# A change to a kernel

A Trainium2 kernel in raw Bass. Each change is traced through the code before it is run; then its result is given, and at the end why.

## The inputs

From the reference program:

~~~python
D_MODEL = 1024
BATCH = 1
SEQ = 128
DEPTH = 1
DEC_BATCH = 1
DEC_SEQ = 512
PAST_LEN = 128
GRID_W = 64
N_FOURIER_GROUPS = 4
FOURIER_GROUP_DIM = 128
D_FOURIER = N_FOURIER_GROUPS * FOURIER_GROUP_DIM
RWKV_HEAD_DIM = 64
D_RWKV = D_MODEL
N_RWKV_HEADS = D_RWKV // RWKV_HEAD_DIM
LORA_W = 64
LORA_A = 64
LORA_G = 128
N_DIR = 2
SHORT_CONV = 3
GN_EPS = 64e-5
N_EXPERTS = 16
CAPACITY_FACTOR = 2
D_EXPERT = 2048
LN_EPS = 1e-5
DEEPNORM_ALPHA = (2.0 * DEPTH) ** 0.25
DEEPNORM_BETA = (8.0 * DEPTH) ** -0.25
IN_WIDTHS = (D_FOURIER, 3 * D_RWKV, N_DIR * LORA_W, N_DIR * LORA_A, LORA_G, D_MODEL, D_MODEL)
D_IN = sum(IN_WIDTHS)
SPLIT_POINTS = tuple(sum(IN_WIDTHS[:i + 1]) for i in range(len(IN_WIDTHS) - 1))
kernel_name = "fnet_rwkv7_ec_moe_diffusion_step"
_drawn_inputs = setup_inputs
def setup_inputs(seed: int = 0) -> dict:
    key = jax.random.key(seed)
    ks = iter(jax.random.split(key, 40))
    nrm = lambda shape, s: jax.random.normal(next(ks), shape, jnp.float32) * s
    D, R, H, N, E, L = D_MODEL, D_RWKV, N_RWKV_HEADS, RWKV_HEAD_DIM, N_EXPERTS, DEPTH
    conv_center = jnp.zeros((SHORT_CONV, 1), jnp.float32).at[SHORT_CONV // 2].set(1.0)
    return {
        "x_prompt": nrm((BATCH, SEQ, D), 1.0),
        "x_sample": nrm((DEC_BATCH, DEC_SEQ, D), 1.0),
        "state_fwd": nrm((DEC_BATCH, L, H, N, N), 0.5),
        "state_bwd": nrm((DEC_BATCH, L, H, N, N), 0.5),
        "c": nrm((DEC_BATCH, D), 1.0),
        "c_ctx": nrm((D,), 1.0),
        "w_ada": nrm((L, D, 6 * D), 0.5 * D ** -0.5),
        "b_ada": nrm((L, 6 * D), 0.02),
        "w_in": nrm((L, D, D_IN), D ** -0.5),
        "conv_w": conv_center + nrm((L, SHORT_CONV, 3 * R), 0.2),
        "w_decay0": jax.random.uniform(next(ks), (L, N_DIR, R), jnp.float32, -6.0, -1.0),
        "w_decay_up": nrm((L, N_DIR, LORA_W, R), 0.1 * LORA_W ** -0.5),
        "a0": nrm((L, N_DIR, R), 0.1),
        "a_up": nrm((L, N_DIR, LORA_A, R), 0.1 * LORA_A ** -0.5),
        "g_up": nrm((L, LORA_G, R), LORA_G ** -0.5),
        "k_k": 0.85 + nrm((L, R), 0.05),
        "k_a": 1.0 + nrm((L, R), 0.05),
        "r_k": nrm((L, H, N), 0.1),
        "gn_g": 1.0 + nrm((L, R), 0.05),
        "gn_b": nrm((L, R), 0.02),
        "w_fo": nrm((L, D_FOURIER, D), D_FOURIER ** -0.5),
        "w_ro": nrm((L, R, D), R ** -0.5),
        "w_out": nrm((L, D, D), DEEPNORM_BETA * D ** -0.5),
        "ln1_g": 1.0 + nrm((L, D), 0.05),
        "ln1_b": nrm((L, D), 0.02),
        "w_router": nrm((L, D, E), D ** -0.5),
        "w_e1": nrm((L, E, D, D_EXPERT), D ** -0.5),
        "w_e3": nrm((L, E, D, D_EXPERT), D ** -0.5),
        "w_e2": nrm((L, E, D_EXPERT, D), DEEPNORM_BETA * D_EXPERT ** -0.5),
        "ln2_g": 1.0 + nrm((L, D), 0.05),
        "ln2_b": nrm((L, D), 0.02),
    }
def setup_inputs(seed=0):
    import zlib
    import numpy as np
    out = dict(_drawn_inputs(seed))
    spreads = {}
    factors = {'state_fwd': 8.0,
     'state_bwd': 8.0,
     'w_decay_up': 7.616,
     'gn_g': 27.6,
     'gn_b': 64.0,
     'ln1_b': 2.833,
     'ln2_b': 2.772}
    for name, (base, spread) in spreads.items():
        noise = np.random.default_rng([zlib.crc32(name.encode()), seed]).standard_normal(out[name].shape)
        drawn = base * np.exp(spread * noise) if base else spread * noise
        out[name] = __import__('jax').numpy.asarray(drawn.astype(out[name].dtype))
    for name, factor in factors.items():
        out[name] = (out[name] * factor).astype(out[name].dtype)
    return out
~~~

## The kernel

This version passes the check below. Parts that the changes do not touch are left out, as marked.

~~~python
from contextlib import ExitStack
import numpy as np
import concourse.bass as bass
from concourse import mybir
F32, F32R, BF16 = mybir.dt.float32, mybir.dt.float32r, mybir.dt.bfloat16
ALU = mybir.AluOpType
ACT = mybir.ActivationFunctionType
P = 128
DM = 1024
KD = DM // P
LAT, CTX = 512, 128
TOK = LAT + CTX
NT = TOK // P
CT = NT - 1
HD = 64
# ... lines 16 to 18 left out
NE = 16
DE = 2048
CAP_L, CAP_C = 2 * LAT // NE, 2 * CTX // NE
CAP = CAP_L + CAP_C
# ... lines 23 to 25 left out
DECAY = float(np.exp(-0.5))
# ... lines 27 to 31 left out
def shape_constants():
# ... lines 33 to 53 left out
    cl, sl = dft(LAT)
# ... lines 55 to 57 left out
    c["iota_slot"] = np.tile(np.arange(1, CAP + 1, dtype=np.float32), (P, 1))
    c["tok_id"] = (np.arange(P)[:, None] + P * np.arange(NT)[None, :]).astype(np.float32)
    return c
# ... lines 61 to 66 stand in the diff
    NCH = len(CHUNKS)
    TILES = [(ch, c) for ch, (_, n) in enumerate(CHUNKS) for c in range(n)]
    END = [sum(n for _, n in CHUNKS[:ch + 1]) for ch in range(NCH)]
    T_LORA, T_RKV, T_GATE, T_ALL = FG, FG + 3, FG + 3 + 3 * KD, len(TILES)
# ... lines 71 to 74 left out
    with ExitStack() as ctx:
        sb = lambda n, s, dt=F32: ctx.enter_context(nc.sbuf_tensor(n, s, dt))
        sem = lambda n: ctx.enter_context(nc.semaphore(n))
# ... lines 78 to 87 left out
        cT = sb("condT", [P, KD, 2])
        w_ada = [sb(f"w_ada{j}", [P, KD, RW]) for j in range(2)]
        bias, mod, modT = sb("b_ada_sb", [P, NR, CW]), sb("mod_sb", [P, NR - 2, CW]), sb("modT", [P, 2, KD, 2])
        conv_rows, conv = sb("conv_rows", [9 * KD, P]), sb("conv_sb", [P, 9 * KD])
        ob = [sb(f"projected{q}", [P, TOK]) for q in range(4)]
        late = w_ada[0][:, :, :].rearrange("p k n -> p (k n)")
        dlat = late[:, 0:2 * CT * LAT].rearrange("p (m t n) -> p m t n", m=2, t=CT)
        dch, dctx = [late[:, (2 * CT + a) * LAT:(2 * CT + a) * LAT + 2 * P] for a in range(2)]
        x_flat = x[:, :, :].rearrange("p t n -> p (t n)")
        z = x_flat[:, 0:4 * NT * P].rearrange("p (s t n) -> p s t n", s=2, t=NT)
        uT = x_flat[:, 4 * NT * P:4 * NT * P + FG * TOK].rearrange("p (g n) -> p g n", g=FG)
# ... lines 99 to 110 stand in the diff
        s_raw, s_hi, s_lo = [sem(f"s_w_in{j}") for j in range(3)], sem("s_w_in_hi"), sem("s_w_in_lo")
        s_pr, s_mid, s_byv, s_bya = sem("s_product"), sem("s_middle_tap"), sem("s_evicted_dve"), sem("s_evicted_act")
# ... lines 113 to 115 left out
        wa_view = d["w_ada"][0].rearrange("(k p) n -> p k n", p=P)
# ... lines 117 to 120 left out
            else:
                eng.wait_ge(s_bya, c + 1 - FG if c < T_RKV else c + 1 - FG - 3 * KD)
# ... lines 123 to 129 stand in the diff
            def store(c):
                evicted(sp, c)
                q = (c - T_RKV) % 4
                n, i = divmod(c - T_RKV, KD) if c < T_GATE else divmod(c - T_GATE, KD)
                dst = d["rkv"][i, n] if c < T_GATE else d["gates"][i, n]
                sp.dma_start(dst, ob[q][:, :]).then_inc(s_ob[q], 16)
            sp.dma_start(cond[0:1, :], d["c"]).then_inc(s_cond, 16)
# ... lines 137 to 151 stand in the diff
                sp.wait_ge(s_mm, r - 1)
                load_ada(r)
            for ch in range(NCH):
# ... lines 155 to 157 left out
                for c in range(END[ch] - CHUNKS[ch][1], END[ch]):
                    if c >= T_RKV:
                        store(c)
                    if c - 2 in MOD_AT:
                        r = MOD_AT[c - 2]
                        sp.wait_ge(s_mm, r + 1)
# ... lines 164 to 170 left out
                    if c - 4 in MOD_AT and MOD_AT[c - 4] == NR - 1:
                        sp.wait_ge(s_mod, NR)
                        for a in range(CP):
                            for j in range(2):
                                dst = d["mod"].rearrange("a (r c n) -> a c r n", c=CP, n=CW)[j, a:a + 1, 2:NR, :]
                                sp.dma_start(dst, mod[32 * a + j:32 * a + j + 1, :, :]).then_inc(s_out, 16)
# ... lines 177 to 180 left out
            sp.wait_ge(s_out, 16 * 2 * CP)
# ... lines 182 to 184 left out
        def modulated(eng, k):
            for c0, c1, j in ((0, LAT, 0), (LAT, TOK, 1)):
                src, dst = wide[k % 3][:, c0:c1], h_raw[:, k, c0:c1]
                if k % 2 == 0:
                    ins = eng.tensor_scalar(dst, src, modT[:, 1, k, j:j + 1], modT[:, 0, k, j:j + 1], ALU.mult, ALU.add)
                else:
                    ins = eng.activation(dst, src, ACT.Identity, scale=modT[:, 1, k, j:j + 1], bias=modT[:, 0, k, j:j + 1])
            return ins
        @block.vector
        def _(v):
# ... lines 195 to 197 left out
            v.tensor_copy(cT[:, :, :], ps_small[:, 0:2 * KD].rearrange("p (k c) -> p k c", c=2))
            v.tensor_copy(conv[:, :], ps_small[:, 128:128 + 9 * KD]).then_inc(s_ct, 1)
            v.wait_ge(s_bias, 16 * 2 * CP)
            def biased(r):
                v.wait_ge(s_mm, r + 1)
# ... lines 203 to 209 stand in the diff
                v.wait_ge(s_hi, ch + 1)
                v.tensor_tensor(w_lo[ch % 3][:, :, 0:n * P], raw[ch % 3][:, :, 0:n * P], w_hi[ch % 2][:, :, 0:n * P], ALU.subtract).then_inc(s_lo, 1)
# ... lines 212 to 214 left out
            def tap(c, shift):
                src, dst, n = wide[c % 2], ob[(c - T_RKV) % 4], c - T_RKV
                col = (1 - shift) * 3 * KD + n
                for s0, s1 in ((max(0, -shift), HALF), (HALF, LAT - max(0, shift)), (LAT + max(0, -shift), TOK - max(0, shift))):
                    o = s0 if s0 < HALF else 512 + s0 - HALF
                    ins = v.scalar_tensor_tensor(dst[:, s0 + shift:s1 + shift], src[:, o:o + s1 - s0], conv[:, col:col + 1],
# ... lines 221 to 225 left out
            turned = ps_small[:, 64:64 + 4 * KD].rearrange("p (m k c) -> p m k c", m=2, c=2)
            v.tensor_copy(modT[:, 0, :, :], turned[:, 0, :, :])
            v.tensor_scalar(modT[:, 1, :, :], turned[:, 1, :, :], 1.0, None, ALU.add).then_inc(s_mt, 1)
# ... lines 229 to 240 left out
            for c in range(T_ALL):
# ... lines 242 to 254 left out
                if c in DFT2_AT:
# ... lines 256 to 258 left out
                    v.tensor_copy(fT[:, g, LAT:TOK], ps_fctx).then_inc(s_fs, 1)
        @block.tensor
        def _(pe):
            def turn_x(k):
                if k >= 3:
                    pe.wait_ge(s_ht[(k - 3) % 2], (k - 3) // 2 + 1)
                for t in range(NT):
                    if k == 0:
                        pe.wait_ge(s_x[t], 16)
# ... lines 268 to 279 stand in the diff
                ch, at = TILES[c]
# ... lines 281 to 283 left out
                for k in range(KD):
                    if c == 0:
                        pe.wait_ge(s_hlo, k + 1)
                    cols = slice(at * P, (at + 1) * P)
# ... lines 288 to 312 left out
            pe.transpose(ps_small[:, 128:128 + 9 * KD], conv_rows[:, :], ident[0:9 * KD, 0:9 * KD])
            pe.wait_ge(s_act, 1)
# ... lines 315 to 322 stand in the diff
            pe.wait_ge(s_mod, 2)
            for m in range(2):
                for k in range(KD):
# ... lines 326 to 332 stand in the diff
            for c in range(T_ALL):
# ... lines 334 to 336 left out
                if c in DFT1_AT:
                    if c == min(DFT1_AT):
                        pe.wait_ge(s_dft, 64)
                        pe.wait_ge(s_mod, NR)
# ... lines 341 to 344 left out
        def _(act):
            def high(ch):
# ... lines 347 to 349 left out
                    act.wait_ge(s_pr, END[ch - 2])
# ... lines 351 to 356 stand in the diff
                if k % 2:
# ... lines 358 to 390 left out
def scan_phase(nc, d, ident, lora, spare):
    NG, NPROB = NT, 4
    ORDER = [0, 3, 1, 2, 4]
    POS = {g: n for n, g in enumerate(ORDER)}
    GROUPS, CHUNKS, BANKS = ((0, 2), (2, 4), (4, 5)), (slice(0, 4, 3), slice(1, 3, 1), slice(4, 5, 1)), ((0, 1), (2, 3), (4, 5))
# ... lines 396 to 400 left out
    HALVES = (slice(0, HD), slice(HD, P))
# ... lines 402 to 409 left out
    with ExitStack() as ctx:
        sb = lambda n, s, dt=F32: ctx.enter_context(nc.sbuf_tensor(n, s, dt))
        sem = lambda n: ctx.enter_context(nc.semaphore(n))
# ... lines 413 to 424 left out
        AR = [[sb(f"AR{m}{n}", [P, NT, 2, P]) for n in range(2)] for m in range(2)]
        K = [sb(f"K{n}", [P, TOK]) for n in range(2)]
        B = [sb(f"B{n}", [P, TOK]) for n in range(2)]
# ... lines 428 to 432 left out
        TT, M = [spare[:, n * NG * NPROB * P:(n + 1) * NG * NPROB * P].rearrange("p (g q n) -> p g q n", g=NG, q=NPROB)
# ... lines 434 to 441 left out
        F = [ctx.enter_context(nc.psum_tensor(f"ps_scan{n}", [P, 1024], F32)) for n in range(4)]
# ... lines 443 to 448 left out
        ps_of = lambda bk, b, n=NPROB: bk[:, 0:(GROUPS[b][1] - GROUPS[b][0]) * n * HD].rearrange("p (c q n) -> p c q n", q=n, n=HD)
        U = lambda dr, c: M[:, c, 2 * dr, :]
        Sp = lambda dr, c: Sfirst[dr][:, :] if c == latent(dr, 0) else M[:, c, 2 * dr + 1, :]
        wide = ((0, LAT), (LAT, TOK))
        s_const, s_masks, s_parps, s_clear = sem("s_scan_const"), sem("s_masks"), sem("s_par_ps"), sem("s_states_clear")
        s_rkv, s_wup, s_wg, s_stin = sem("s_rkv"), sem("s_w_up"), sem("s_w_g"), sem("s_state_in")
        s_turn, s_kk, s_pe_turn = sem("s_turn"), sem("s_kk"), sem("s_pe_turn")
# ... lines 456 to 472 left out
        rows = [("w_decay0", 0, 16), ("a0", 16, 16), ("k_k", 32, 8), ("k_a", 40, 8), ("r_k", 48, 8), ("gn_g", 56, 8), ("gn_b", 64, 8)]
# ... lines 474 to 485 left out
        def _(sp):
# ... lines 487 to 498 left out
            def await_(signal, value):
                sp.wait_ge(signal, value)
                sp.sem_inc(s_turn, 1)
# ... lines 502 to 505 left out
            def loads(i, first=False):
                if not first:
                    await_(s_job, NJ * (i - 1) + JOBS.index(J_ST) + 1)
                sp.dma_start(w_dec[:, :], d["w_decay_up"][0].rearrange("e r c -> (e r) c")[:, bass.ts(i, P)]).then_inc(s_wup, 16)
                sp.dma_start(w_rate[:, :], d["a_up"][0].rearrange("e r c -> (e r) c")[:, bass.ts(i, P)]).then_inc(s_wup, 16)
# ... lines 511 to 514 left out
            def load_gate(i):
                sp.dma_start(w_g[:, :], d["g_up"][0][:, bass.ts(i, P)]).then_inc(s_wg, 16)
# ... lines 517 to 925 left out
        def _(v):
# ... lines 927 to 965 left out
            def operands(i, m, dr, which):
                for n in which:
                    e = (e1, e2)[(3 * dr + n) % 2]
                    v.wait_ge(s_e, 6 * i + 3 * dr + n + 1)
                    if n == 0:
                        ins = v.tensor_tensor(AR[m][dr][:, :, 1, :], r.rearrange("p (t n) -> p t n", t=NT), chunks(e), ALU.mult)
                    elif n == 1:
                        ins = v.scalar_tensor_tensor(AR[m][dr][:, :, 0, :], chunks(kk), -1.0, chunks(e), ALU.mult, ALU.mult)
                    else:
                        v.tensor_tensor(K[dr][:, :], K[dr][:, :], e[:, :], ALU.mult)
                        ins = v.tensor_tensor(B[dr][:, :], rate[dr][:, :], e[:, :], ALU.mult)
                    ins.then_inc(s_eu, 1)
# ... lines 978 to 1012 left out
            def norm(n, i, m):
                if n == 0:
                    v.wait_ge(s_mu, i + 1)
                    v.scalar_tensor_tensor(y, ps[:, 0:TOK], -1.0 / HD, y, ALU.mult, ALU.add).then_inc(s_yc, 1)
# ... lines 1017 to 1041 left out
            def state(i, m, n):
                for dr in range(2):
# ... lines 1044 to 1046 left out
                    for h in range(2):
                        hs = slice(h * HD, (h + 1) * HD)
                        src, e = b_chain(dr, c)[hs, 2 * P + h * HD:2 * P + (h + 1) * HD], eT[m][hs, dr, 0, c:c + 1]
                        if c == CT:
                            ins = v.tensor_scalar(Sctx[dr][hs, hs], src, e, None, ALU.mult)
                        else:
                            v.scalar_tensor_tensor(S[m][dr][hs, hs], src, e, S[m][dr][hs, hs], ALU.mult, ALU.add)
                    if c == CT:
                        ins.then_inc(s_s, 1)
# ... lines 1056 to 1058 left out
            def body(i, m, first, last):
# ... lines 1060 to 1065 left out
                for rd in range(TOP):
                    for b in range(NGR):
# ... lines 1068 to 1072 left out
                        if rd < TOP - 1:
                            v.wait_ge(s_dtt, i * NS + n + 1)
                            if rd < TOP - 2:
                                v.tensor_tensor(wide_of(TD, b), wide_of(TD, b), ps_of(b_z(b), b), ALU.add).then_inc(s_tt, 1)
                            else:
                                for hs in HALVES:
                                    ins = v.tensor_tensor(TT[hs, CHUNKS[b], :, hs], wide_of(TD, b)[hs], ps_of(b_z(b), b)[hs], ALU.add)
                                ins.then_inc(s_tt, 1)
                            v.wait_ge(s_dt, i * ND + n + 1)
                            v.tensor_tensor(wide_of(T, b), wide_of(T, b), ps_of(b_dt(b), b), ALU.add).then_inc(s_t, 1)
                for n in CHAIN[:-1]:
                    state(i, m, n)
            for n in range(NSLOT):
                front(n, 0, 0)
# ... lines 1087 to 1093 stand in the diff
        sb = lambda n, s: ctx.enter_context(nc.sbuf_tensor(n, s, F32))
        sem = lambda n: ctx.enter_context(nc.semaphore(n))
        fT, ygT = sb("fourierT", [P, FG, TOK]), sb("ygT", [P, KD, TOK])
        PARTS = ((FG, fT), (KD, ygT))
        w = [[sb(f"w_merge{j}_{n}", [P, kt, P]) for n, (kt, _) in enumerate(PARTS)] for j in range(2)]
# ... lines 1099 to 1108 left out
        sm, logit = sb("softmax_stats", [P, 3, NT]), sb("logit_sb", [P, NT, NE])
# ... lines 1110 to 1112 left out
        F = [ctx.enter_context(nc.psum_tensor(f"ps_merge{n}", [P, 1024], F32)) for n in range(4)]
        s_w, s_wo, s_vec, s_x = [sem("s_w_merge0"), sem("s_w_merge1")], sem("s_w_out"), sem("s_vec"), sem("s_x_again")
        s_mm, s_mt, s_gate = sem("s_merge_mm"), sem("s_mergedT"), [sem("s_gate_sb0"), sem("s_gate_sb1")]
        s_o, s_osb, s_st, s_sd, s_x1 = sem("s_out_mm"), sem("s_mix_added"), sem("s_ln1_var"), sem("s_ln1_std"), sem("s_x1")
        s_h2t, s_h2s, s_lg, s_mx, s_ex, s_af = (sem("s_h2_tr"), sem("s_h2T"), sem("s_logits"), sem("s_logit_max"),
                                                sem("s_exp_logits"), sem("s_aff_tok"))
        s_xn, s_x1f = sem("s_normed"), sem("s_x1_final")
        s_at, s_pos, s_pt, s_h2 = sem("s_aff_tr"), sem("s_slots"), sem("s_slots_tr"), sem("s_h2")
# ... lines 1121 to 1124 left out
        def _(sp):
# ... lines 1126 to 1138 left out
            for t in range(NT):
                src = d["x_sample"][0, t * P:(t + 1) * P, :] if t < CT else d["x_prompt"][0]
                sp.dma_start(x1[:, t, :], src).then_inc(s_x, 16)
# ... lines 1142 to 1147 stand in the diff
                for j in range(2):
                    sp.wait_ge(s_mm, 4 * i + 2 * j - 2)
# ... lines 1150 to 1152 left out
            for t in range(NT):
# ... lines 1154 to 1156 left out
                sp.dma_start(d["x1"][t * P:(t + 1) * P, :], x1[:, t, :]).then_inc(s_x1, 16)
            sp.wait_ge(s_x1, 2 * 16 * NT)
        @block.scalar
        def _(act):
            def turned(t):
                act.wait_ge(s_h2t, t + 1)
# ... lines 1163 to 1178 stand in the diff
                g_.wait_ge(s_xn, t + 1)
                g_.tensor_scalar(x1[:, t, :], x1[:, t, :], mv[:, t, 0:1], mv[:, t, 3:4], ALU.subtract, ALU.mult)
                g_.drain()
                g_.tensor_tensor(x1[:, t, :], x1[:, t, :], lng[:, :], ALU.mult)
                g_.drain()
                g_.tensor_tensor(x1[:, t, :], x1[:, t, :], lnb[:, :], ALU.add).then_inc(s_x1f, 1)
        @block.tensor
        def _(pe):
            with pe.Fori(0, KD // 2) as i:
                for j in range(2):
                    pe.wait_ge(s_w[j], 32 * i + 32)
                    pe.wait_ge(s_mt, 2 * i + j + 1)
                    for n, (kt, x) in enumerate(PARTS):
                        if j == 0:
                            pe.wait_ge(s_in[n], 16)
                        for c0, c1 in ((0, LAT), (LAT, TOK)):
                            for k in range(kt):
                                last = pe.matmul(F[2 * j + n][:, c0:c1], w[j][n][:, k, :], x[:, k, c0:c1], start=(k == 0), stop=(k == kt - 1))
# ... lines 1197 to 1210 stand in the diff
                    pe.wait_ge(s_h2s, t)
                for k in range(KD):
                    last = pe.transpose(F[0][:, k * P:(k + 1) * P], h2[:, t, k * P:(k + 1) * P], ident[:, :])
                last.then_inc(s_h2t, 1)
            def logits(t):
                pe.wait_ge(s_h2s, t + 1)
# ... lines 1217 to 1240 stand in the diff
            last.then_inc(s_pt, 1)
        @block.vector
        def _(v):
            v.sem_inc(s_mt, 2)
            with v.Fori(0, KD // 2) as i:
                for j in range(2):
                    v.wait_ge(s_gate[j], 16 * i + 16)
                    for n in range(2):
                        v.wait_ge(s_mm, 4 * i + 2 * j + n + 1)
                        v.tensor_tensor(gate[j][:, n, :], gate[j][:, n, :], F[2 * j + n][:, 0:TOK], ALU.mult)
# ... lines 1251 to 1257 stand in the diff
                v.drain()
                v.tensor_tensor(h2[:, 0, :], sc2[j][:, :], lnb[:, :], ALU.mult)
                v.drain()
                v.tensor_tensor(sh2[j][:, :], sh2[j][:, :], h2[:, 0, :], ALU.add)
# ... lines 1262 to 1268 stand in the diff
                v.tensor_tensor(y, F[2 + t % 2][:, :], g1b[j][:, :], ALU.mult).then_inc(s_osb, 1)
                v.drain()
                v.scalar_tensor_tensor(x1[:, t, :], x1[:, t, :], ALPHA, y, ALU.mult, ALU.add)
                v.drain()
                for n in range(2):
                    v.bn_stats(stats[:, n, :], x1[:, t, n * 512:(n + 1) * 512])
# ... lines 1275 to 1277 left out
                v.tensor_scalar(mv[:, t, 2:3], mv[:, t, 1:2], LN_EPS, None, ALU.add).then_inc(s_st, 1)
# ... lines 1279 to 1282 left out
                v.scalar_tensor_tensor(y, y, mv[:, t, 3:4], sh2[j][:, :], ALU.mult, ALU.add).then_inc(s_h2, 1)
            lg = F[1][:, 0:NT * NE].rearrange("p (t e) -> p t e", t=NT)
            def softmax(n):
                ts = SETS[n]
# ... lines 1287 to 1291 left out
                v.tensor_tensor(logit[:, ts, :], lg[:, ts, :], per(0), ALU.subtract).then_inc(s_mx, 1)
                v.wait_ge(s_ex, n + 1)
                v.tensor_reduce(sm[:, 1, ts], logit[:, ts, :], mybir.AxisListType.X, ALU.add)
                v.drain()
                v.reciprocal(sm[:, 2, ts], sm[:, 1, ts])
                v.drain()
                v.tensor_tensor(affT[:, ts, :], logit[:, ts, :], per(2), ALU.mult).then_inc(s_af, 1)
            def choose(c0, c1, rounds):
                for _ in range(rounds):
                    v.max(top8[:, :], work[:, c0:c1])
# ... lines 1302 to 1314 stand in the diff
            choose(LAT, TOK, CAP_C // 8)
            v.tensor_scalar(mask[:, :], work[:, :], 0.0, None, ALU.is_lt)
            v.drain()
            for c0, c1 in ((0, LAT), (LAT, TOK)):
                v.tensor_tensor_scan(pos[:, c0:c1], ones[:, c0:c1], mask[:, c0:c1], float(CAP_L if c0 else 0), ALU.mult, ALU.add)
            v.drain()
# ... lines 1321 to 1327 stand in the diff
    NBUF, STEP, ROUND = 8, 6, 24
    W1, W3, W2 = range(3)
    A, B = slice(0, CAP_L), slice(CAP_L, CAP)
    GRP = [slice(32 * g, 32 * g + CAP_C) for g in range(4)]
    UP, DOWN = slice(HD, P), slice(0, HD)
    with ExitStack() as ctx:
# ... lines 1334 to 1340 stand in the diff
        slot_tok = [sb(f"slot_tok{j}", [CAP, 1], mybir.dt.uint32) for j in range(2)]
        row = [sb(f"row_out{j}", [CAP, 1], mybir.dt.uint32) for j in range(2)]
        xg = [t[0:CAP, :] for t in spare]
        gt, gN = [[sb(f"{n}{j}", [CAP, 2]) for j in range(2)] for n in ("gate_slot", "gate_slot_next")]
        g2row = sb("gate2_slot", [CAP, DM])
        sg, sgB = sb("sigmoid_lat", [P, FH]), sb("sigmoid_ctx", [P, 512])
        hid, hidB = sb("hidden", [CAP, FH]), sb("hidden_ctx", [HD, 512])
        hT = sb("hiddenT", [P, FK, CAP])
        ye = [sb(f"ye{j}", [CAP, DM]) for j in range(2)]
        psA = ctx.enter_context(nc.psum_tensor("ps_h_lat", [P, FH], F32))
        psB = ctx.enter_context(nc.psum_tensor("ps_h_ctx", [P, 512], F32))
        psT = ctx.enter_context(nc.psum_tensor("ps_t", [P, 1024], F32))
        psY = ctx.enter_context(nc.psum_tensor("ps_y_lat", [P, 512], F32))
# ... lines 1354 to 1360 stand in the diff
        s_yc, s_ye, s_pe_turn = sem("s_y_copied"), sem("s_ye"), sem("s_pe_turn2")
# ... lines 1362 to 1373 left out
        def landed(eng, i, p):
# ... lines 1375 to 1380 left out
        def _(sp):
            def load(i, p):
# ... lines 1383 to 1386 left out
                else:
                    e, hf = (2 * i - 1, 1) if s == 0 else (2 * i + (s - 1) // 2, (s - 1) % 2)
                    f0 = hf * FK + (n - 4) * KQ
# ... lines 1390 to 1397 stand in the diff
                for p in range(ROUND):
                    if first and p in (4, 5):
                        continue
                    if not first or p >= NBUF:
                        consumed(sp, i, p - NBUF)
                        sp.sem_inc(s_turn, 1)
# ... lines 1404 to 1416 left out
        def _(act):
# ... lines 1418 to 1420 left out
            def sigmoid(i, s):
                consumed(act, i, STEP * s + 3)
                act.activation(sg[UP, :], psA[UP, :], ACT.Sigmoid)
                for g in (2, 3):
                    ins = act.activation(sgB[GRP[g], :], psB[GRP[g], :], ACT.Sigmoid)
                ins.then_inc(s_sg, 1)
            def copied(i, j):
# ... lines 1428 to 1435 left out
                for g in range(4):
                    ins = act.activation(ye[j][B, g * 256:(g + 1) * 256], psYB[GRP[g], 0:256], ACT.Copy)
                ins.then_inc(s_yc, 1)
# ... lines 1439 to 1453 left out
        def _(g_):
            def fetch(n):
                g_.wait_ge(s_ids, n + 1)
                g_.sem_inc(s_fetch, 1)
# ... lines 1458 to 1460 left out
            def add_rows(i, j):
# ... lines 1462 to 1464 left out
                g_.sem_inc(s_fetch, 1)
                g_.indirect_dma_start(out=d["x1"], out_offset=bass.IndirectOffsetOnAxis(ap=row[j][:, 0:1], axis=0),
                                      in_=ye[j][:, :], in_offset=None, compute_op=ALU.add).then_inc(s_out[j], 16)
# ... lines 1468 to 1477 left out
        def _(pe):
# ... lines 1479 to 1486 left out
            def turn_x(n, m):
                j, h = m // 2, m % 2
                if h == 0:
                    pe.wait_ge(s_xg[j], 16 * n + 16)
                if m == 0:
                    pe.wait_ge(s_ids, n + 1)
                else:
                    pe.wait_ge(s_xt, 4 * n + m)
                for k in range(KH):
                    last = pe.transpose(psG[:, k * CAP:(k + 1) * CAP], xg[j][:, (h * KH + k) * P:(h * KH + k + 1) * P], ident[0:CAP, 0:CAP])
                last.then_inc(s_xtr, 1)
# ... lines 1498 to 1523 left out
            def turn(i, s):
                pe.wait_ge(s_hh, 4 * i + s + 1)
                pe.sem_inc(s_pe_turn, 1)
                for f in range(FK):
                    last = pe.transpose(tfv[:, f // 4, f % 4, :], hid[:, f * P:(f + 1) * P], ident[0:CAP, 0:CAP])
                last.then_inc(s_tr, 1)
# ... lines 1530 to 1587 left out
        def _(v):
# ... lines 1589 to 1597 left out
            def chosen(n):
                v.wait_ge(s_id, n + 1)
                ids = [psG[0:CAP, KH * CAP + 2 * j:KH * CAP + 2 * j + 2] for j in range(2)]
                for j in range(2):
                    v.tensor_copy(slot_tok[j][:, :], ids[j][:, 1:2])
                    ins = v.tensor_copy(gN[j][:, :], ids[j])
                ins.then_inc(s_ids, 1)
            def turned(n, m):
                j, h = m // 2, m % 2
                v.wait_ge(s_xtr, 4 * n + m + 1)
                v.tensor_copy(xT[j][:, h * KH:(h + 1) * KH, :], psG[:, 0:KH * CAP].rearrange("p (k c) -> p k c", c=CAP)).then_inc(s_xt, 1)
            def gate_up(i, s):
# ... lines 1610 to 1615 left out
                for c in range(2):
                    ins = v.tensor_tensor(hid[B, c * 512:(c + 1) * 512], hidB[GRP[c], :], psB[GRP[c], :], ALU.mult)
                ins.then_inc(s_hh, 1)
# ... lines 1619 to 1622 left out
            def body(i, first, last):
                for s in range(4):
# ... lines 1625 to 1634 left out
                    if s == 3 and not last:
                        turned(i + 1, 0)
                    gate_up(i, s)
                    if s == 3 and not last:
                        turned(i + 1, 1)
                    if s == 0 and not first:
# ... lines 1641 to 1647 stand in the diff
            chosen(0)
            v.wait_ge(s_g2, 32)
            v.tensor_scalar(g2row[:, :], g2row[:, :], 1.0 / ALPHA, None, ALU.mult)
            for m in range(2):
                turned(0, m)
            rounds(v, body)
            gated(NR - 1, 1)
def combine_phase(nc, d, lng, lnb):
    EPS = LN_EPS / (ALPHA * ALPHA)
    ASIDE = (1, 3)
    with ExitStack() as ctx:
        sb = lambda n, s, dt=F32: ctx.enter_context(nc.sbuf_tensor(n, s, dt))
        sem = lambda n: ctx.enter_context(nc.semaphore(n))
# ... lines 1661 to 1667 left out
        def _(sp):
            for t in range(NT):
                sp.dma_start(x[:, t, :], d["x1"][t * P:(t + 1) * P, :]).then_inc(s_x[t], 16)
            for t in (0, 2, 1, 4, 3):
                sp.wait_ge(s_fin[t], 1)
                dst = d["y_sample"][0, t * P:(t + 1) * P, :] if t < CT else d["y_prompt"][0]
                sp.dma_start(dst, x[:, t, :]).then_inc(s_out, 16)
# ... lines 1675 to 1684 left out
        def _(g_):
            for n, t in enumerate(ASIDE):
                g_.wait_ge(s_sc, n + 1)
                g_.tensor_tensor(x[:, t, :], x[:, t, :], lnb[:, :], ALU.add).then_inc(s_fin[t], 1)
        @block.vector
        def _(v):
            for t in range(NT):
# ... lines 1692 to 1697 left out
                v.tensor_scalar(mv[:, t, 2:3], mv[:, t, 1:2], EPS, None, ALU.add).then_inc(s_st, 1)
# ... lines 1699 to 1702 left out
                if t not in ASIDE:
                    v.scalar_tensor_tensor(x[:, t, :], x[:, t, :], mv[:, t, 3:4], lnb[:, :], ALU.mult, ALU.add).then_inc(s_fin[t], 1)
def layer(nc, d):
    sb = lambda ctx, n, s: ctx.enter_context(nc.sbuf_tensor(n, s, F32))
# ... lines 1707 to 1712 stand in the diff
                lora = [sb(lo, f"lora{n}", [P, TOK]) for n in range(3)]
                first = nc.free_semaphores[0]
# ... lines 1715 to 1724 stand in the diff
          "w_router", "w_e1", "w_e3", "w_e2", "ln2_g", "ln2_b"]
OUTPUTS = [("y_prompt", (1, CTX, DM)), ("y_sample", (1, LAT, DM)), ("new_state_fwd", (1, 1, 16, HD, HD)),
           ("new_state_bwd", (1, 1, 16, HD, HD))]
def kernel(**inputs):
# ... lines 1729 to 1738 left out
    d["mod"] = nc.dram_tensor("mod_scratch", (2, 6 * DM), F32).ap()
    d["fT"] = nc.dram_tensor("fourierT_scratch", (P, FG, TOK), F32).ap()
    d["yg"] = nc.dram_tensor("ygT_scratch", (P, KD, TOK), F32).ap()
    d["rkv"] = nc.dram_tensor("rkv_scratch", (KD, 3, P, TOK), F32).ap()
    d["gates"] = nc.dram_tensor("gates_scratch", (KD, 2, P, TOK), F32).ap()
    d["x1"] = nc.dram_tensor("x1_scratch", (TOK, DM), F32).ap()
# ... lines 1745 to 1748 left out
~~~

## The check

Each version is built for the chip and then run in the instruction-level simulator with its race detector on. The run must end, and the outputs must be finite and agree with the reference within bounds. A version can fail by a data race, a semaphore race, a deadlock, NaN or inf, wrong values, a read of memory that it has not written, or a refusal by the build. The simulator fills memory that was never written with NaN and refuses most reads of bytes that still belong to an earlier tile.

## Change 1, to the kernel above

~~~diff
--- before.py
+++ after.py
@@ -61,6 +61,7 @@
 def front_phase(nc, d, ident, x, lora):
     CW, CP, NR = 256, 4, 6
     RW = CP * CW
+    KHALF = (slice(0, KD // 2), slice(KD // 2, KD))
     HALF = TOK // 2
     GROUPS = [(0, FG), (COL_LORA, 3)] + [(COL_RKV + n * DM, KD) for n in range(3)] + [(COL_GATE + n * DM, KD) for n in range(2)]
     CHUNKS = [(col + c * P, min(2, n - c)) for col, n in GROUPS for c in range(0, n, 2)]
@@ -99,12 +100,13 @@
         fT = uT
         wide = [ctx.enter_context(nc.psum_tensor(f"ps_in{j}", [P, 1024], F32)) for j in range(4)]
         ps_mod, ps_small = wide[3][:, 0:512], wide[3][:, 512:1024]
+        ps_of = lambda r: wide[0] if r == 1 else ps_mod
         ps_f, ps_fctx = wide[3][:, 512:1024], wide[3][:, 0:P]
         split = lambda a: a.rearrange("p (b n) -> p b n", b=2)
         tile_of = lambda c: split(wide[c % 2][:, :])[:, :, 0:HALF]
         s_cond, s_bias, s_id, s_x = sem("s_cond"), sem("s_bias"), sem("s_ident"), [sem(f"s_x{t}") for t in range(NT)]
         s_sig, s_act, s_ctr, s_ct = sem("s_cond_sig"), sem("s_cond_act"), sem("s_cond_tr"), sem("s_condT")
-        s_wa, s_mm, s_mod = [sem("s_wada0"), sem("s_wada1")], sem("s_mod_mm"), sem("s_mod_sb")
+        s_wa, s_mm, s_mod = [[sem(f"s_wada{j}{h}") for h in range(2)] for j in range(2)], sem("s_mod_mm"), sem("s_mod_sb")
         s_mtr, s_mt, s_out = sem("s_modT_tr"), sem("s_modT"), sem("s_mod_out")
         s_cr, s_dft = sem("s_conv_rows"), sem("s_dft")
         s_tr, s_ht, s_hhi, s_hlo = sem("s_x_tr"), [sem("s_h_dve"), sem("s_h_act")], sem("s_hT_hi"), sem("s_hT_lo")
@@ -123,7 +125,8 @@
         @block.sync
         def _(sp):
             def load_ada(r):
-                sp.dma_start(w_ada[r % 2][:, :, :], wa_view[:, :, r * RW:(r + 1) * RW]).then_inc(s_wa[r % 2], 16)
+                for ks, landed in zip(KHALF, s_wa[r % 2]):
+                    sp.dma_start(w_ada[r % 2][:, ks, :], wa_view[:, ks, r * RW:(r + 1) * RW]).then_inc(landed, 16)
             def load_w(ch):
                 col, n = CHUNKS[ch]
                 sp.dma_start(raw[ch % 3][:, :, 0:n * P], w_view[:, :, col:col + n * P]).then_inc(s_raw[ch % 3], 16)
@@ -137,15 +140,11 @@
             sp.dma_start(cond[1:2, :], d["c_ctx"].rearrange("(a n) -> a n", a=1)).then_inc(s_cond, 16)
             sp.dma_start(ident[:, :], d["ident"]).then_inc(s_id, 16)
             sp.dma_start(conv_rows[:, :], d["conv_w"][0].rearrange("t (j p) -> (t j) p", p=P)).then_inc(s_cr, 16)
+            load_ada(0)
+            load_ada(1)
             for t in range(NT):
                 src = d["x_sample"][0, t * P:(t + 1) * P, :] if t < CT else d["x_prompt"][0]
                 sp.dma_start(x[:, t, :], src).then_inc(s_x[t], 16)
-            load_ada(0)
-            load_ada(1)
-            b_view = d["b_ada"].rearrange("a (r c n) -> (a c) r n", c=CP, n=CW)
-            for c in range(CP):
-                for j in range(2):
-                    sp.dma_start(bias[32 * c + j:32 * c + j + 1, :, :], b_view[c:c + 1, :, :]).then_inc(s_bias, 16)
             for ch in range(3):
                 load_w(ch)
             for r in range(2, 4):
@@ -203,7 +202,7 @@
                 for c in range(CP):
                     rows = slice(32 * c, 32 * c + 2)
                     dst = head[:, r, c * CW:(c + 1) * CW] if r < 2 else mod[rows, r - 2, :]
-                    ins = v.tensor_tensor(dst, ps_mod[rows, 0:CW], bias[rows, r, :], ALU.add)
+                    ins = v.tensor_tensor(dst, ps_of(r)[rows, 0:CW], bias[rows, r, :], ALU.add)
                 ins.then_inc(s_mod, 1)
             def low(ch):
                 n = CHUNKS[ch][1]
@@ -268,12 +267,13 @@
                     last = pe.transpose(wide[k % 3][:, t * P:(t + 1) * P], x[:, t, k * P:(k + 1) * P], ident[:, :])
                 last.then_inc(s_tr, 1)
             def modulation(r):
-                pe.wait_ge(s_wa[r % 2], 16 * (r // 2) + 16)
-                if r >= 1:
+                if r >= 2:
                     pe.wait_ge(s_mod, r)
                 for k in range(KD):
+                    if k % KHALF[1].start == 0:
+                        pe.wait_ge(s_wa[r % 2][k > 0], 16 * (r // 2) + 16)
                     for c in range(CP):
-                        last = pe.matmul(ps_mod[32 * c:32 * c + 2, 0:CW], cT[:, k, :], w_ada[r % 2][:, k, c * CW:(c + 1) * CW],
+                        last = pe.matmul(ps_of(r)[32 * c:32 * c + 2, 0:CW], cT[:, k, :], w_ada[r % 2][:, k, c * CW:(c + 1) * CW],
                                          start=(k == 0), stop=(k == KD - 1))
                 last.then_inc(s_mm, 1)
             def product(c):
@@ -315,8 +315,6 @@
             for k in range(KD):
                 last = pe.transpose(ps_small[:, 2 * k:2 * k + 2], act_c[:, k * P:(k + 1) * P], ident[0:2, 0:2])
             last.then_inc(s_ctr, 1)
-            for k in range(3):
-                turn_x(k)
             pe.wait_ge(s_ct, 1)
             modulation(0)
             modulation(1)
@@ -326,7 +324,7 @@
                     o = 64 + (m * KD + k) * 2
                     last = pe.transpose(ps_small[:, o:o + 2], head[:, m, k * P:(k + 1) * P], ident[0:2, 0:2])
             last.then_inc(s_mtr, 1)
-            for k in range(3, KD):
+            for k in range(KD):
                 turn_x(k)
             for n in range(2):
                 pe.wait_ge(s_ht[n], KD // 2)
@@ -351,6 +349,10 @@
                 act.activation(w_hi[ch % 2][:, :, 0:n * P], raw[ch % 3][:, :, 0:n * P], ACT.Copy).then_inc(s_hi, 1)
             act.wait_ge(s_cond, 32)
             act.activation(sig[:, :], cond[:, :], ACT.Sigmoid).then_inc(s_sig, 1)
+            b_view = d["b_ada"].rearrange("a (r c n) -> (a c) r n", c=CP, n=CW)
+            for c in range(CP):
+                for j in range(2):
+                    act.dma_start(bias[32 * c + j:32 * c + j + 1, :, :], b_view[c:c + 1, :, :]).then_inc(s_bias, 16)
             high(0)
             act.wait_ge(s_mt, 1)
             for k in range(KD):
@@ -1087,7 +1089,7 @@
             tiles(v, body)
             for n in range(N_GATE + 1):
                 norm(n, KD - 1, 1)
-def merge_phase(nc, d, ident, x1, affT, posT):
+def merge_phase(nc, d, ident, x1, affT, posT, slot_consts):
     G1, SH2, SC2 = 2 * DM, 3 * DM, 4 * DM
     SETS = (slice(0, CT), slice(CT, NT))
     with ExitStack() as ctx:
@@ -1142,6 +1144,8 @@
             for j in range(2):
                 for dst, col in ((g1b, G1), (sc2, SC2), (sh2, SH2)):
                     sp.dma_start(dst[j][:, :], d["mod"][j:j + 1, col:col + DM].to_broadcast([P, DM])).then_inc(s_vec, 16)
+            for dst, name in zip(slot_consts, ("iota_slot", "tok_id")):
+                sp.dma_start(dst[:, :], d[name]).then_inc(s_vec, 16)
             sp.dma_start(lng[:, :], d["ln1_g"].to_broadcast([P, DM])).then_inc(s_vec, 16)
             sp.dma_start(lnb[:, :], d["ln1_b"].to_broadcast([P, DM])).then_inc(s_vec, 16)
             with sp.Fori(1, KD // 2) as i:
@@ -1163,16 +1167,21 @@
                 if t >= 2:
                     act.wait_ge(s_lg, t - 1)
                 act.activation(h2T[t % 2][:, :, :], F[0][:, :].rearrange("p (k n) -> p k n", k=KD), ACT.Copy).then_inc(s_h2s, 1)
-            for t in range(NT):
+            def root(t):
                 act.wait_ge(s_st, t + 1)
                 act.activation(mv[:, t, 2:3], mv[:, t, 2:3], ACT.Sqrt).then_inc(s_sd, 1)
+            def exps(n):
+                act.wait_ge(s_mx, n + 1)
+                act.activation(logit[:, SETS[n], :], logit[:, SETS[n], :], ACT.Exp).then_inc(s_ex, 1)
+            for t in range(CT):
+                root(t)
                 if t >= 1:
                     turned(t - 1)
-            for n, ts in enumerate(SETS):
-                if n:
-                    turned(CT)
-                act.wait_ge(s_mx, n + 1)
-                act.activation(logit[:, ts, :], logit[:, ts, :], ACT.Exp).then_inc(s_ex, 1)
+            turned(CT - 1)
+            exps(0)
+            root(CT)
+            turned(CT)
+            exps(1)
         @block.gpsimd
         def _(g_):
             for t in range(NT):
@@ -1197,14 +1206,15 @@
                         last.then_inc(s_mm, 1)
             pe.wait_ge(s_mt, KD + 2)
             pe.wait_ge(s_wo, 32)
-            def out(t):
+            def out(t, parts=((0, 0, KD), (1, 0, KD))):
                 if t >= 2:
                     pe.wait_ge(s_osb, t - 1)
-                for n in range(2):
-                    for k in range(KD):
+                for n, k0, k1 in parts:
+                    for k in range(k0, k1):
                         last = pe.matmul(F[2 + t % 2][:, n * 512:(n + 1) * 512], mT[:, k, t * P:(t + 1) * P],
                                          w_out[:, k, n * 512:(n + 1) * 512], start=(k == 0), stop=(k == KD - 1))
-                last.then_inc(s_o, 1)
+                if parts[-1] == (1, parts[-1][1], KD):
+                    last.then_inc(s_o, 1)
             def turn(t):
                 pe.wait_ge(s_h2, t + 1)
                 if t >= 1:
@@ -1217,24 +1227,29 @@
                 for k in range(KD):
                     last = pe.matmul(F[1][:, t * NE:(t + 1) * NE], h2T[t % 2][:, k, :], w_r[:, k, :], start=(k == 0), stop=(k == KD - 1))
                 last.then_inc(s_lg, 1)
-            out(0)
-            out(1)
-            for t in range(2, NT):
+            def affinities(n):
+                pe.wait_ge(s_af, n + 1)
+                for t in range(NT)[SETS[n]]:
+                    last = pe.transpose(F[3][0:NE, t * P:(t + 1) * P], affT[:, t, 0:NE], ident[:, :])
+                last.then_inc(s_at, 1)
+            for t in range(CT):
                 out(t)
-                turn(t - 2)
+                if t >= 2:
+                    turn(t - 2)
                 if t >= 3:
                     logits(t - 3)
+            out(CT, ((0, 0, KD),))
+            turn(CT - 2)
+            logits(CT - 3)
             turn(CT - 1)
             logits(CT - 2)
             logits(CT - 1)
+            out(CT, ((1, 0, KD // 2),))
+            affinities(0)
+            out(CT, ((1, KD // 2, KD),))
             turn(CT)
-            for n, ts in enumerate(SETS):
-                pe.wait_ge(s_af, n + 1)
-                for t in range(NT)[ts]:
-                    last = pe.transpose(F[3][0:NE, t * P:(t + 1) * P], affT[:, t, 0:NE], ident[:, :])
-                last.then_inc(s_at, 1)
-                if n == 0:
-                    logits(CT)
+            logits(CT)
+            affinities(1)
             pe.wait_ge(s_pos, 1)
             for t in range(NT):
                 last = pe.transpose(F[2][:, 512 + t * NE:512 + (t + 1) * NE], pos[:, t * P:(t + 1) * P], ident[0:NE, 0:NE])
@@ -1251,7 +1266,7 @@
                     v.drain()
                     v.tensor_tensor(mT[:, bass.ds(2 * i + j, 1), :].rearrange("p a n -> p (a n)"), gate[j][:, 0, :], gate[j][:, 1, :],
                                     ALU.add).then_inc(s_mt, 1)
-            v.wait_ge(s_vec, 16 * 8)
+            v.wait_ge(s_vec, 16 * 10)
             v.wait_ge(s_x, 16 * NT)
             for j in range(2):
                 v.tensor_scalar(sc2[j][:, :], sc2[j][:, :], 1.0, None, ALU.add)
@@ -1262,7 +1277,7 @@
                 v.tensor_tensor(sc2[j][:, :], sc2[j][:, :], lng[:, :], ALU.mult)
             v.memset(ones[:, :], 1.0)
             v.drain()
-            for t in range(NT):
+            def normalise(t):
                 j = t // CT
                 y = h2[:, t, :]
                 v.wait_ge(s_o, t + 1)
@@ -1302,13 +1317,17 @@
                     v.drain()
                     v.match_replace(work[:, c0:c1], top8[:, :], work[:, c0:c1], -1.0)
                     v.drain()
+            for t in range(CT):
+                normalise(t)
             softmax(0)
             v.wait_ge(s_at, 1)
             v.tensor_copy(work[:, 0:LAT], F[3][0:NE, 0:LAT])
             v.drain()
-            choose(0, LAT, CAP_L // 16)
+            choose(0, LAT, 3)
+            normalise(CT)
+            choose(0, LAT, 4)
             softmax(1)
-            choose(0, LAT, CAP_L // 16)
+            choose(0, LAT, 1)
             v.wait_ge(s_at, 2)
             v.tensor_copy(work[:, LAT:TOK], F[3][0:NE, LAT:TOK])
             v.drain()
@@ -1321,7 +1340,7 @@
             v.tensor_tensor(pos[:, :], pos[:, :], mask[:, :], ALU.mult).then_inc(s_pos, 1)
             v.wait_ge(s_pt, 1)
             v.tensor_copy(posT[:, :, 0:NE], F[2][:, 512:512 + NT * NE].rearrange("p (t e) -> p t e", t=NT))
-def expert_phase(nc, d, ident, affT, posT, spare):
+def expert_phase(nc, d, ident, affT, posT, spare, slot_consts):
     G2 = 5 * DM
     NR, HF, KQ = NE // 2, 2, 4
     FH, FK = DE // HF, DE // HF // P
@@ -1334,7 +1353,7 @@
         sb = lambda n, s, dt=F32: ctx.enter_context(nc.sbuf_tensor(n, s, dt))
         sem = lambda n: ctx.enter_context(nc.semaphore(n))
         raw = [sb(f"w_piece{b}", [P, KQ, DM]) for b in range(NBUF)]
-        iota, tokid = sb("iota_slot_sb", [P, CAP]), sb("tok_id_sb", [P, NT])
+        iota, tokid = slot_consts
         cur, colv = sb("slot_cur", [P, NT, 2]), sb("gate_tok", [P, NT, 2, 2])
         sel_l, sel_c = sb("sel_lat", [P, CT, 2, CAP_L]), sb("sel_ctx", [P, 2, CAP_C])
         xT = [sb(f"xT{j}", [P, KD, CAP]) for j in range(2)]
@@ -1354,7 +1373,7 @@
         psYB = ctx.enter_context(nc.psum_tensor("ps_y_ctx", [P, 512], F32))
         psG = ctx.enter_context(nc.psum_tensor("ps_gather", [P, 512], F32))
         s_raw, s_used = [sem(f"s_piece{b}") for b in range(NBUF)], sem("s_pieces_used")
-        s_cst, s_turn, s_fetch, s_g2 = sem("s_moe_const"), sem("s_load_turn"), sem("s_fetch_turn"), sem("s_gate2")
+        s_turn, s_fetch, s_g2 = sem("s_load_turn"), sem("s_fetch_turn"), sem("s_gate2")
         s_sel, s_id, s_ids, s_xtr, s_xt = sem("s_sel"), sem("s_slot_mm"), sem("s_slot_tok"), sem("s_x_turned"), sem("s_xT")
         s_xg = [sem("s_x_gathered0"), sem("s_x_gathered1")]
         s_sg, s_hh, s_tr, s_ht = sem("s_sigmoid"), sem("s_hidden"), sem("s_hidden_tr"), sem("s_hiddenT")
@@ -1390,8 +1409,6 @@
                     src = views[W2][:, bass.ds(e, 1), f0:f0 + KQ, :]
                 sp.dma_start(raw[p % NBUF][:, :, :], src.rearrange("p a k f -> p (a k) f")).then_inc(s_raw[p % NBUF], 16)
             def consts():
-                sp.dma_start(iota[:, :], d["iota_slot"]).then_inc(s_cst, 16)
-                sp.dma_start(tokid[:, :], d["tok_id"]).then_inc(s_cst, 16)
                 for j, rows in enumerate((A, B)):
                     sp.dma_start(g2row[rows, :], d["mod"][j:j + 1, G2:G2 + DM].to_broadcast([rows.stop - rows.start, DM])).then_inc(s_g2, 16)
             def body(i, first, last):
@@ -1641,7 +1658,6 @@
                         gated(i - 1, 1)
                     if s == 2:
                         gated(i, 0)
-            v.wait_ge(s_cst, 32)
             for j in range(2):
                 v.tensor_copy(colv[:, :, j, 1], tokid[:, :])
             select(0)
@@ -1707,6 +1723,7 @@
     with ExitStack() as whole:
         ident = sb(whole, "ident_sb", [P, P])
         affT, posT = sb(whole, "affT", [P, NT, NE]), sb(whole, "posT", [P, NT, NE])
+        slot_consts = sb(whole, "iota_slot_sb", [P, CAP]), sb(whole, "tok_id_sb", [P, NT])
         with ExitStack() as mixer:
             x1 = sb(mixer, "x1", [P, NT, DM])
             with ExitStack() as lo:
@@ -1715,10 +1732,10 @@
                 front_phase(nc, d, ident, x1, lora)
                 nc.sync.sem_clear(range(first, nc.free_semaphores[0]))
                 scan_phase(nc, d, ident, lora, x1[:, :, :].rearrange("p t n -> p (t n)"))
-            merge_phase(nc, d, ident, x1, affT, posT)
+            merge_phase(nc, d, ident, x1, affT, posT, slot_consts)
         with ExitStack() as late:
             ln2 = [sb(late, f"x_gathered{j}", [P, DM]) for j in range(2)]
-            expert_phase(nc, d, ident, affT, posT, ln2)
+            expert_phase(nc, d, ident, affT, posT, ln2, slot_consts)
             combine_phase(nc, d, *ln2)
 INPUTS = ["x_prompt", "x_sample", "state_fwd", "state_bwd", "c", "c_ctx", "w_ada", "b_ada", "w_in", "conv_w", "w_decay0",
           "w_decay_up", "a0", "a_up", "g_up", "k_k", "k_a", "r_k", "gn_g", "gn_b", "w_fo", "w_ro", "w_out", "ln1_g", "ln1_b",
~~~

### Trace

1. Hunks in order.
- `KHALF` in `front_phase`: slices 0:4 and 4:8.
- `ps_of(r)`: `wide[0]` for r=1, else `ps_mod`. `s_wa` becomes 2×2 semaphores.
- `load_ada`: two DMAs, one per k half.
- sync queue: `load_ada(0)` and `load_ada(1)` ahead of the x loads; the bias loads leave it.
- `biased` and `modulation` use `ps_of(r)`; the `s_mod` wait starts at r=2; a wait per half.
- PE: `turn_x(0..2)` move behind the head transposes.
- ScalarE: issues the eight bias DMAs.
- `merge_phase`: takes `slot_consts`, two more DMAs on `s_vec`, count 8 to 10.
- merge ScalarE, PE and VectorE: tile 4 is split off and interleaved with the first top-8 rounds (`out` parts, `affinities`, `normalise`).
- `expert_phase`: `iota, tokid = slot_consts`; `s_cst`, its DMAs and its wait go.
- `layer`: `slot_consts` allocated in `whole`.

2. Half loads. Is each count exact? `s_wa[r % 2][h]` gains 16 per load. For r=0, PE at k=0 waits `s_wa[0][0]` ≥ 16, and at k=4 `s_wa[0][1]` ≥ 16, since `k > 0` indexes as 1. For r=2 both need 32; r=4 needs 48. Load 2 is issued after `sp.wait_ge(s_mm, r - 1)`, that is s_mm ≥ 1, after modulation 0 has passed both its waits. Two loads of one parity are therefore never in flight on one semaphore. Overwriting w_ada[0] is also safe, because s_mm counts the last matmul and the Trainium skill's TensorE page says matmuls complete in program order.

3. The removed wait at r=1. Could modulation 1 collide with VectorE's read for r=0? Modulation 0 writes wide[3] columns 0:256 and VectorE reads them. Modulation 1 now writes wide[0] columns 0:256, another tensor and bank. No earlier printed PE work uses wide[0], as turn_x has moved later. Each of the four c groups sits in its own quadrant (rows 0, 32, 64, 96), so the interleaved `start=(k == 0)` groups do not clear each other: the PSUM page gives clearing per bank × written quadrant. Modulation 2 goes back to `ps_mod` and waits s_mod ≥ 2, which covers biased(0).

4. When does turn_x(0) overwrite wide[0]? VectorE's biased(1) reads wide[0] and its last add raises s_mod to 2. PE has `pe.wait_ge(s_mod, 2)` before the head transposes, and `for k in range(KD): turn_x(k)` stands after them. So the overwrite follows the read.
The head transposes write ps_small at 64 to 95, in a bank neither modulation uses; cT and conv were read out before `s_ct`, which PE waited on.

5. Does the later turn_x starve a consumer? ScalarE waits s_mt before its k loop. s_mt comes from VectorE after the head transposes (s_mtr), which need s_mod ≥ 2, s_bias = 128, s_ct and the w_ada loads. None needs turn_x. For k=3, turn_x waits for s_ht[0] ≥ 1, from the consumer of k=0, whose turn precedes it on PE. No cycle.

6. Bias on the ScalarE queue. The eight DMAs stand after `sig` and before `high(0)`; their only predecessor wait is s_cond ≥ 32, supplied by the sync queue. Both queues are HWDGE, plain copies are legal on either. VectorE waits for 16·2·CP = 128, which is 8·16, and no other line increments s_bias. The bias destinations are distinct single partitions. Closed.

7. Slot constants. Old s_vec total: 6 broadcasts plus lng and lnb, 8. New total 10, and VectorE waits 160, which only all ten full completions give. The printed GpSimd, ScalarE and PE streams of merge have no s_vec wait that could be met early.
In expert_phase VectorE copies `tokid`; VectorE itself passed 160 in merge. The removed `s_cst` wait was on VectorE alone. The bodies of `select` are left out. Both buffers live in `whole`, so neither is released between the phases. The added 80·4 + 5·4 = 340 bytes per partition during front, scan and merge is small; the total cannot be formed.

8. PE order for merge by hand. out(0), out(1); out(2) (s_osb ≥ 1), turn(0); out(3) (s_osb ≥ 2), turn(1), logits(0); out(4) half 0 (s_osb ≥ 3); turn(2), logits(1), turn(3), logits(2), logits(3); out(4) half 1 k 0..3; affinities(0); k 4..7; turn(4), logits(4), affinities(1).
s_o: `parts[-1] == (1, parts[-1][1], KD)` is (0,0,8) against (1,0,8), false; (1,0,4) against (1,0,8), false; (1,4,8), true. So s_o reaches 5 once, after the full sum.

9. Is the split accumulation intact? Half 1 lies in F[2] columns 512:1024, its own bank. Start is given at k=0 only. Between k=3 and k=4 PE writes only F[3][0:16, 0:512] by affinities(0). No start touches F[2]'s second bank, so the bits stay set and k=4 adds. F[2] was last read for t=2, covered by s_osb ≥ 3.

10. F[3] and F[1]. affinities(0) overwrites F[3] bank 0, last read by normalise(3); it waits s_af ≥ 1, and VectorE raises that after normalise(3). affinities(1) uses F[3] columns 512:640, the other bank, free by the same argument, so it cannot hit the `work` copy. F[1] holds all logits in one bank: does logits(4) hit softmax(0)'s reads? logits(4) stands behind affinities(0) on PE, whose s_af wait follows `v.tensor_tensor(logit..., lg...)`. Ordered.

11. ScalarE by hand: root 0; root 1, turned 0; root 2, turned 1; root 3, turned 2; turned 3; exps 0; root 4; turned 4; exps 1. turned(2) needs s_h2t 3 and s_lg 1; logits(0) precedes turn(2). turned(3) needs s_lg 2; logits(1) precedes turn(3). logits(3) needs s_h2s 4, from turned(3), which depends on neither logits(2) nor logits(3). turned(4) needs s_lg 3. No wait points back.

12. VectorE: normalise 0..3, softmax(0) (s_ex 1 after turned 3), s_at 1 after affinities(0), copy, three rounds, normalise(4) needing s_o 5, which PE gives after affinities(0). It needs s_sd from root(4), and exps(0) is already done by then. s_h2 5 releases turn(4), turned(4), logits(4). Four rounds, softmax(1), s_ex 2 from exps(1), one round, s_at 2. Loop-free, as affinities(1) needs only s_af 2.

13. Values. 3+4+1 = 8 rounds = CAP_L/8, as 4+4 before. Each round ends with `v.drain()` after match_replace, so work and top8 are settled across the interposed normalise and softmax. normalise(4) writes h2, x1, mv and stats for t=4, named apart from work, logit and affT; the allocation lines of some of these are left out. Pos transposes into F[2] bank 1 follow s_pos, hence after normalise(4)'s read.

14. Forecast: a pass. The riskiest new access is turn_x(0) overwriting wide[0] after modulation 1; `pe.wait_ge(s_mod, 2)` closes it. What remains is unseen aliasing of `work` and the 340 bytes of space.

Verdict before the run: it passes the check (chance of passing: 89 in 100).

### Result

The version passed the check. It also gave the right result on a Trainium2 chip.

## Why change 1 passed

A near version failed with a semaphore race:

~~~text
SemaphoreRace: PE (I-577) waits for semaphore $112 s_wada0 >= 16, which can be met by SP (I-56) (incremented it to 16) and also by SP (I-57) (incremented it to 32): on hardware the wait may pass after either.
~~~

From that version to this one:

~~~diff
--- before.py
+++ after.py
@@ -107,5 +107,5 @@
         s_cond, s_bias, s_id, s_x = sem("s_cond"), sem("s_bias"), sem("s_ident"), [sem(f"s_x{t}") for t in range(NT)]
         s_sig, s_act, s_ctr, s_ct = sem("s_cond_sig"), sem("s_cond_act"), sem("s_cond_tr"), sem("s_condT")
-        s_wa, s_mm, s_mod = [sem("s_wada0"), sem("s_wada1")], sem("s_mod_mm"), sem("s_mod_sb")
+        s_wa, s_mm, s_mod = [[sem(f"s_wada{j}{h}") for h in range(2)] for j in range(2)], sem("s_mod_mm"), sem("s_mod_sb")
         s_mtr, s_mt, s_out = sem("s_modT_tr"), sem("s_modT"), sem("s_mod_out")
         s_cr, s_dft = sem("s_conv_rows"), sem("s_dft")
@@ -126,6 +126,6 @@
         def _(sp):
             def load_ada(r):
-                for ks in KHALF:
-                    sp.dma_start(w_ada[r % 2][:, ks, :], wa_view[:, ks, r * RW:(r + 1) * RW]).then_inc(s_wa[r % 2], 16)
+                for ks, landed in zip(KHALF, s_wa[r % 2]):
+                    sp.dma_start(w_ada[r % 2][:, ks, :], wa_view[:, ks, r * RW:(r + 1) * RW]).then_inc(landed, 16)
             def load_w(ch):
                 col, n = CHUNKS[ch]
@@ -272,5 +272,5 @@
                 for k in range(KD):
                     if k % KHALF[1].start == 0:
-                        pe.wait_ge(s_wa[r % 2], 32 * (r // 2) + 16 + 16 * (k > 0))
+                        pe.wait_ge(s_wa[r % 2][k > 0], 16 * (r // 2) + 16)
                     for c in range(CP):
                         last = pe.matmul(ps_of(r)[32 * c:32 * c + 2, 0:CW], cT[:, k, :], w_ada[r % 2][:, k, c * CW:(c + 1) * CW],
@@ -1168,14 +1168,19 @@
                     act.wait_ge(s_lg, t - 1)
                 act.activation(h2T[t % 2][:, :, :], F[0][:, :].rearrange("p (k n) -> p k n", k=KD), ACT.Copy).then_inc(s_h2s, 1)
-            for t in range(NT):
+            def root(t):
                 act.wait_ge(s_st, t + 1)
                 act.activation(mv[:, t, 2:3], mv[:, t, 2:3], ACT.Sqrt).then_inc(s_sd, 1)
+            def exps(n):
+                act.wait_ge(s_mx, n + 1)
+                act.activation(logit[:, SETS[n], :], logit[:, SETS[n], :], ACT.Exp).then_inc(s_ex, 1)
+            for t in range(CT):
+                root(t)
                 if t >= 1:
                     turned(t - 1)
-            for n, ts in enumerate(SETS):
-                if n:
-                    turned(CT)
-                act.wait_ge(s_mx, n + 1)
-                act.activation(logit[:, ts, :], logit[:, ts, :], ACT.Exp).then_inc(s_ex, 1)
+            turned(CT - 1)
+            exps(0)
+            root(CT)
+            turned(CT)
+            exps(1)
         @block.gpsimd
         def _(g_):
~~~

The place where the near version broke is the split of `load_ada` into two DMAs per round. Each half now has its own semaphore: `for ks, landed in zip(KHALF, s_wa[r % 2])` increments `landed` by 16, and PE waits `pe.wait_ge(s_wa[r % 2][k > 0], 16 * (r // 2) + 16)`. So the value 16 on one semaphore can come from one DMA only. The next load of the same parity and half waits for `s_mm`, which the modulation before it raises after passing both its waits.

The near version put both halves on one `s_wa[r % 2]` and waited for 16, then 32. Its message names that pair: PE waits `s_wada0 >= 16`, which I-56 or I-57 can meet. The rule is in the message and in the Trainium skill's DMA page: DMAs of one queue need not complete in FIFO order, and two in flight on one semaphore can fill each other's count, so matmuls for k 0 to 3 could read a half that has not landed.

The other moved orders hold too: `pe.wait_ge(s_mod, 2)` stands before `turn_x(0)` overwrites `wide[0]`, and between the two calls that make the second half of `out(CT)` PE writes only `F[3]`, not their bank. The near diff also regroups the ScalarE `root` and `exps` calls; its message says nothing about them. By the printed code the old grouping would have stopped as well: `root(CT)` stood before `turned(CT - 1)` and waits for `normalise(CT)`, which needs the rest of `out(CT)`, and PE reaches that only after `logits(CT - 1)`, which waits for `turned(CT - 1)`.

The trace in hindsight. The forecast was right. Step 2 decided it: one semaphore per half, with values 16, 32 and 48 for r = 0, 2 and 4, and "never in flight on one semaphore". Step 14 ranked the `wide[0]` overwrite as riskiest, while the near run broke at the split load; step 2 had already closed it. Step 7 rested on left-out `select` bodies and an unformed space total, and step 13 on left-out allocations; the pass settles these for the build and the simulator. The chip's right result is a separate run and shows no stale half there, though it does not prove every order.

To carry over. When one DMA is split so that compute can start on the first part, check that each part in flight has its own semaphore, since a partial count on a shared one does not say which part landed.
